# A change to a kernel

A Trainium2 kernel in raw Bass. Each change is traced through the code before it is run; then its result is given, and at the end why.

## The inputs

From the reference program:

~~~python
D_MODEL = 1024
BATCH = 1
SEQ = 512
DEPTH = 2
N_MIXERS = 2
N_HEADS = 8
QK_NOPE_DIM = 128
QK_ROPE_DIM = 64
V_HEAD_DIM = 128
Q_LORA_RANK = 512
KV_LORA_RANK = 256
ROPE_THETA = 10000.0
Q_BLOCK = 128
POOL_WINDOWS = (2, 4, 8, 16)
N_POOL_GROUPS = len(POOL_WINDOWS)
POOL_GROUP_DIM = D_MODEL // N_POOL_GROUPS
D_FF_DENSE = 2688
N_EXPERTS = 8
TOP_K = 2
D_FF_EXPERT = 1344
MOE_BLOCK = 256
RMS_EPS = 1e-6
N_MLA_LAYERS = (DEPTH + 1) // 2
N_POOL_LAYERS = DEPTH // 2
kernel_name = "hybrid_mla_pool_moe_decoder"
_drawn_inputs = setup_inputs
def setup_inputs(seed: int = 0) -> dict:
    key = jax.random.key(seed)
    ks = iter(jax.random.split(key, 32))
    def w(shape, fan_in):
        return jax.random.normal(next(ks), shape, jnp.float32) * (fan_in ** -0.5)
    def gain(shape):
        return 1.0 + 0.05 * jax.random.normal(next(ks), shape, jnp.float32)
    LA, LB = N_MLA_LAYERS, N_POOL_LAYERS
    x = jax.random.normal(next(ks), (BATCH, SEQ, D_MODEL), jnp.float32)
    positions = (jnp.arange(SEQ, dtype=jnp.int32)[None, :]
                 + jax.random.randint(next(ks), (BATCH, 1), 0, 1024, dtype=jnp.int32))
    return {
        "x": x,
        "positions": positions,
        "attn_norm": gain((DEPTH, D_MODEL)),
        "ffn_norm": gain((DEPTH, D_MODEL)),
        "mla_w_down": w((LA, D_MODEL, Q_LORA_RANK + KV_LORA_RANK + QK_ROPE_DIM), D_MODEL),
        "mla_q_norm": gain((LA, Q_LORA_RANK)),
        "mla_w_uq": w((LA, Q_LORA_RANK, N_HEADS * (QK_NOPE_DIM + QK_ROPE_DIM)), Q_LORA_RANK),
        "mla_kv_norm": gain((LA, KV_LORA_RANK)),
        "mla_w_ukv": w((LA, KV_LORA_RANK, N_HEADS * (QK_NOPE_DIM + V_HEAD_DIM)), KV_LORA_RANK),
        "mla_w_o": w((LA, N_HEADS * V_HEAD_DIM, D_MODEL), N_HEADS * V_HEAD_DIM),
        "pool_w": w((LB, N_POOL_GROUPS, POOL_GROUP_DIM, POOL_GROUP_DIM), POOL_GROUP_DIM),
        "pool_scale": gain((LB, D_MODEL)),
        "ffn_w_gate": w((LA, D_MODEL, D_FF_DENSE), D_MODEL),
        "ffn_w_up": w((LA, D_MODEL, D_FF_DENSE), D_MODEL),
        "ffn_w_down": w((LA, D_FF_DENSE, D_MODEL), D_FF_DENSE),
        "moe_router": w((LB, D_MODEL, N_EXPERTS), D_MODEL),
        "moe_w_gate": w((LB, N_EXPERTS, D_MODEL, D_FF_EXPERT), D_MODEL),
        "moe_w_up": w((LB, N_EXPERTS, D_MODEL, D_FF_EXPERT), D_MODEL),
        "moe_w_down": w((LB, N_EXPERTS, D_FF_EXPERT, D_MODEL), D_FF_EXPERT),
        "final_norm": gain((D_MODEL,)),
    }
def setup_inputs(seed=0):
    import zlib
    import numpy as np
    out = dict(_drawn_inputs(seed))
    spreads = {}
    factors = {'mla_q_norm': 2.741}
    for name, (base, spread) in spreads.items():
        noise = np.random.default_rng([zlib.crc32(name.encode()), seed]).standard_normal(out[name].shape)
        drawn = base * np.exp(spread * noise) if base else spread * noise
        out[name] = __import__('jax').numpy.asarray(drawn.astype(out[name].dtype))
    for name, factor in factors.items():
        out[name] = (out[name] * factor).astype(out[name].dtype)
    return out
~~~

## The kernel

This version passes the check below. Parts that the changes do not touch are left out, as marked.

~~~python
from contextlib import ExitStack
import concourse.bass as bass
import numpy as np
from concourse import mybir
F32 = mybir.dt.float32
F32R = mybir.dt.float32r
BF16 = mybir.dt.bfloat16
I32 = mybir.dt.int32
ACT = mybir.ActivationFunctionType
ALU = mybir.AluOpType
AX = mybir.AxisListType
P = 128
D = 1024
S = 512
T = S // P
KD = D // P
H = 8
NOPE = 128
ROPE = 64
# ... lines 20 to 23 left out
FF = 2688
FT = FF // P
FG = 3
FI = FT // FG
E = 8
FE = 1344
FEF = FE // P
FTAIL = FE - FEF * P
WINDOWS = (2, 4, 8, 16)
WMAX = max(WINDOWS)
GD = D // len(WINDOWS)
EPS = 1e-6
# ... lines 36 to 47 stand in the diff
UNIT = 1024
SLOTS = 8
STAGES = 8
STAGES_OWN = 6
class plan_weights:
    def __init__(self):
        self.at = {}
        flat = []
        def add(name, slots, stages, twice=()):
            for j, (slot, stage) in enumerate(zip(slots, stages)):
                flat.append(((name, j), slot, stage, 2 if j in twice else 1))
        add("down", range(8), (0, 1, 2, 3, 4, 5, 0, 1))
        for _ in range(H // 2):
            add("pair", (0, 1, 2), (2, 3, 4))
        add("wo", (3, 4, 5, 6, 7, 0, 1, 2), (5, 0, 1, 2, 3, 4, 5, 0))
# ... lines 63 to 73 stand in the diff
            back = n - last[stage] if stage in last else None
            last[stage] = n
            seen.setdefault(place, []).append((n, uses[stage], back, slot, stage))
        for place, times in seen.items():
            inner = 4 if place[0] == "step" else 1
            backs = [b for _, _, b, _, _ in times if b is not None]
            n0, u0, _, slot, stage = times[0]
            dn, du = (times[1][0] - n0, times[1][1] - u0) if len(times) > 1 else (0, 0)
            jn, ju = (times[inner][0] - n0, times[inner][1] - u0) if len(times) > inner else (0, 0)
            if place[0] == "tail":
                dn = du = 0
            self.at[place] = (n0, u0, dn, du, jn, ju, min(backs) if backs else None, slot, stage)
    def unit(self, name, j, i=0, job=0):
        n0, _, dn, _, jn, _, _, _, _ = self.at[name, j]
        return i * dn + job * jn + n0
    def landed(self, name, j, i=0, job=0):
        _, u0, _, du, _, ju, _, _, _ = self.at[name, j]
        return (i * du + job * ju + u0) * 16
    def back(self, name, j):
        return self.at[name, j][6]
    def slot(self, name, j):
        return self.at[name, j][7]
    def stage(self, name, j):
        return self.at[name, j][8]
def trunk(nc, a, out):
    plan = plan_weights()
    with ExitStack() as ctx:
        def sb(name, shape, dt=F32):
            return ctx.enter_context(nc.sbuf_tensor(name, shape, dt))
        def sem(name):
            return ctx.enter_context(nc.semaphore(name))
        bank = [ctx.enter_context(nc.psum_tensor(f"bank{b}", [P, 512], F32)) for b in range(8)]
        w_hi = sb("w_hi", [P, SLOTS, UNIT], F32R)
        w_lo = sb("w_lo", [P, SLOTS, UNIT], F32R)
        stage_own = sb("stage_own", [P, STAGES_OWN, UNIT])
        big_hi = sb("big_hi", [P, 8 * S], F32R)
        big_lo = sb("big_lo", [P, 8 * S], F32R)
        act_hi_mem = sb("act_hi_mem", [P, 6 * S], F32R)
        act_lo_mem = sb("act_lo_mem", [P, 6 * S], F32R)
        h = sb("h", [P, T, D])
        scratch = sb("scratch", [P, 9216])
        cos_t = sb("cos_t", [P, T, ROPE])
        sin_t = sb("sin_t", [P, T, ROPE])
        ident = sb("ident", [P, P])
        ident_b = sb("ident_b", [P, P], BF16)
        causal = sb("causal", [P, P], BF16)
        ones_b = sb("ones_b", [P, P], BF16)
        before_b = sb("before_b", [P, P], BF16)
        zeros = sb("zeros", [P, P])
# ... lines 123 to 128 stand in the diff
        rms = sb("rms", [P, 24])
        neg_max = sb("neg_max", [P, 8])
        row_sum = sb("row_sum", [P, 8])
        row_inv = sb("row_inv", [P, 8])
        picked = sb("picked", [P, T, E], BF16)
        gate0 = sb("gate0", [P, T])
        gate1 = sb("gate1", [P, T])
        dest = sb("dest", [P, 2 * T], I32)
        table = sb("table", [1, 32], I32)
        posi = sb("posi", [P, T], I32)
        iota_e = sb("iota_e", [P, E])
# ... lines 140 to 150 stand in the diff
        xn = view(0, T * D, T)
        junk = view(4096, 1024)
        cn = view(5120, 1792, 2)
        krope_tmp = view(6912, 128, 2)
        gain_c = view(7040, QR + KVR)
        freq = view(5120, ROPE // 2)
        posf = view(5152, T)
        angle, turns, folded, over = (view(5184 + P * n, P, T) for n in range(4))
        trig_arg = view(7808, 384).rearrange("p (a t n) -> p a t n", a=3, t=T)
        gain = view(8192, D)
        qn = view(0, 1024, 2)
        kn = view(1024, 1024, 2)
        v_nat = view(2048, 1024, T)
        qrT = view(3072, 512)
        qr_nat = view(3584, 512)
        rope_tmp = view(4096, 1024, 2)
        probs = view(5120, 2560, 2)
        probsT = view(7680, 1280)
        f_silu = view(4096, 1024, 2)
        f_act = view(5120, 1024, 2)
        xnT = view(5120, 1024, 8)
        pscale = view(6144, 1024)
        ptmp = view(7168, 512)
        route = view(7168, 1024)
        stage_more = view(0, 2048, 2)
# ... lines 176 to 183 stand in the diff
        fjunk = view(6144, 1024)
        def stage(s):
            return stage_own[:, s, :] if s < STAGES_OWN else stage_more[:, s - STAGES_OWN, :]
        xbuf = nc.dram_tensor("xbuf", (XROWS, D), F32, kind="Internal").ap()
        ybuf = nc.dram_tensor("ybuf", (JMAX * C, D), F32, kind="Internal").ap()
        landed = [sem(f"landed{s}") for s in range(STAGES)]
        x_landed = [sem(f"x_landed{t}") for t in range(T)]
        gain_landed = sem("gain_landed")
# ... lines 192 to 208 left out
        weight_lo = sem("weight_lo")
# ... lines 210 to 213 left out
        xn_ready = sem("xn_ready")
# ... lines 215 to 244 left out
        gu_done = sem("gu_done")
        silu_ready = sem("silu_ready")
        prod_ready = sem("prod_ready")
        act_hi = sem("act_hi")
        act_lo = sem("act_lo")
# ... lines 250 to 256 left out
        logits_done = sem("logits_done")
        chosen = sem("chosen")
        exp_gate = sem("exp_gate")
# ... lines 260 to 268 stand in the diff
        h_final = sem("h_final")
        out_ready = sem("out_ready")
        block = ctx.enter_context(nc.Block())
        gains = {"attn0": a["attn_norm"][0:1], "ffn0": a["ffn_norm"][0:1], "attn1": a["attn_norm"][1:2],
                 "ffn1": a["ffn_norm"][1:2], "final": a["final_norm"].rearrange("(o d) -> o d", o=1)}
# ... lines 274 to 278 left out
        m_gate, m_up = (a[n][0].rearrange("e (k p) n -> e p k n", p=P) for n in ("moe_w_gate", "moe_w_up"))
        m_down = a["moe_w_down"][0]
        @block.sync
# ... lines 282 to 288 stand in the diff
                    sp.dma_start(dst, src).then_inc(landed[s], 16)
            def cols(st, k, n):
                return st[:, 0:k * n].rearrange("p (k n) -> p k n", k=k)
            def x_in(t):
                sp.dma_start(h[:, t, :], a["x"][0, t * P:(t + 1) * P, :]).then_inc(x_landed[t], 16)
            def rows(name, k):
                load(name, k, lambda st: [(st[:, 0:rows_of[name].shape[1]], rows_of[name][k * P:(k + 1) * P, :])])
# ... lines 296 to 305 left out
            with sp.Fori(0, H // 2) as pair:
# ... lines 307 to 324 left out
            sp.wait_ge(routed, 1)
            sp.wait_ge(scattered, 16 * 2 * T)
            jobs = sp.value_load(table[0:1, 0:1], min_val=E, max_val=JMAX)
            with sp.Fori(0, jobs) as job:
                e = sp.value_load(table[0:1, bass.ds(job + 1, 1)], min_val=0, max_val=E - 1)
                e_next = sp.value_load(table[0:1, bass.ds(job + 2, 1)], min_val=0, max_val=E - 1)
                def columns(w, ee, off):
                    return w[bass.ds(ee, 1), :, :, bass.ds(off, P)].rearrange("o p k n -> p (o k) n")
                def down_rows(off, n=P):
                    return m_down[bass.ds(e, 1), bass.ds(off, n), :].rearrange("o p n -> p (o n)")
                with sp.Fori(0, (FEF - 2) // 2) as i:
                    for s in range(2):
                        off = i * (2 * P) + s * P
                        load("step", 3 * s, lambda st: [(st, down_rows(off))], i, job)
                        load("step", 3 * s + 1, lambda st: [(cols(st, 8, P), columns(m_gate, e, off + 2 * P))], i, job)
                        load("step", 3 * s + 2, lambda st: [(cols(st, 8, P), columns(m_up, e, off + 2 * P))], i, job)
                load("tail", 0, lambda st: [(st, down_rows((FEF - 2) * P))], 0, job)
                load("tail", 1, lambda st: [(cols(st, 8, P)[:, :, q * FTAIL:(q + 1) * FTAIL],
                                             expert_cols(w, e, FEF, FTAIL)) for q, w in enumerate((m_gate, m_up))], 0, job)
                load("tail", 2, lambda st: [(st, down_rows((FEF - 1) * P))], 0, job)
# ... lines 345 to 350 stand in the diff
        def _(pool):
            steps = [0]
            def link(ins):
# ... lines 354 to 357 left out
            pool.dma_start(gain, gains["attn0"].partition_broadcast(P).rearrange("p o d -> p (o d)")).then_inc(gain_landed, 16)
            pool.dma_start(posi[:, :], a["positions"].rearrange("o (t p) -> p (o t)", p=P),
                           allow_slow_non_contiguous=True).then_inc(pos_landed, 16)
            pool.dma_start(freq, a["rope_freq"].partition_broadcast(P).rearrange("p o d -> p (o d)")
                           ).then_inc(freq_landed, 16)
            pool.dma_start(gain_c[:, 0:QR], a["mla_q_norm"].partition_broadcast(P).rearrange("p o d -> p (o d)")
                           ).then_inc(gainc_landed, 16)
            pool.dma_start(gain_c[:, QR:], a["mla_kv_norm"].partition_broadcast(P).rearrange("p o d -> p (o d)")
# ... lines 366 to 396 left out
            for n, w in enumerate(WINDOWS):
# ... lines 398 to 400 left out
                    link(g.affine_select(out=m[:, n, :], in_=m[:, n, :], compare_op=ALU.is_ge, fill=0.0, base=w - 1,
                                         pattern=[[-1, width]], channel_multiplier=1))
                link(g.tensor_tensor(band[:, n, 0:P], band[:, n, 0:P], ident[:, :], ALU.subtract))
# ... lines 404 to 410 stand in the diff
                               ).then_inc(zero_stored, 16)
            pool.wait_ge(pv_done, H)
            pool.wait_ge(pT_dve, H)
            pool.wait_ge(xn_ready, T)
            pool.dma_start(gain, gains["ffn0"].partition_broadcast(P).rearrange("p o d -> p (o d)")).then_inc(gain_landed, 16)
            pool.wait_ge(xn_ready, 2 * T)
            pool.dma_start(gain, gains["attn1"].partition_broadcast(P).rearrange("p o d -> p (o d)")).then_inc(gain_landed, 16)
            pool.dma_start(pscale, a["pool_scale"].partition_broadcast(P).rearrange("p o d -> p (o d)")
# ... lines 419 to 426 stand in the diff
                pool.indirect_dma_start(out=xbuf, out_offset=bass.IndirectOffsetOnAxis(ap=dest[:, c:c + 1], axis=0),
                                        in_=xn[:, c % T, :], in_offset=None).then_inc(scattered, 16)
            pool.wait_ge(scattered, 16 * 2 * T)
            pool.sem_inc(yn_free, 1)
            pool.dma_start(xg, xbuf[0:C, :].rearrange("(k p) n -> p k n", p=CH)).then_inc(xg_landed, 16)
            jobs = pool.value_load(table[0:1, 0:1], min_val=E, max_val=JMAX)
            with pool.Fori(0, jobs) as job:
                pool.wait_ge(xT_done, job + 1)
                pool.dma_start(xg, xbuf[bass.ds(job * C + C, C), :].rearrange("(k p) n -> p k n", p=CH)
                               ).then_inc(xg_landed, 16)
                pool.wait_ge(y_ready, job + 2)
                pool.dma_start(ybuf[bass.ds(job * C, C), :].rearrange("(k p) n -> p k n", p=CH), yn
# ... lines 439 to 446 stand in the diff
                for k in range(2):
                    pool.indirect_dma_start(out=y_in[:, 2 * (t % 2) + k, :], out_offset=None, in_=ybuf,
                                            in_offset=bass.IndirectOffsetOnAxis(ap=dest[:, k * T + t:k * T + t + 1], axis=0)
                                            ).then_inc(y_gathered[t % 2], 16)
        @block.scalar
        def _(act):
# ... lines 453 to 458 left out
            def split(name, j, i=0, job=0, n=UNIT, parts=P):
                st, sl = plan.stage(name, j), plan.slot(name, j)
                act.wait_ge(landed[st], plan.landed(name, j, i, job))
                s.copy(w_hi[0:parts, sl, 0:n], stage(st)[0:parts, 0:n]).then_inc(weight_hi, 1)
# ... lines 463 to 475 left out
            def c_std_of(t):
                if t < T - 1:
                    act.wait_ge(c_done, t + 1)
                else:
                    act.wait_ge(down_freed, KD)
# ... lines 481 to 486 left out
            def c_hi(t):
# ... lines 488 to 490 left out
                s.copy(ckvT_hi[:, :, tok], bank[3][:, 0:2 * P].rearrange("p (k n) -> p k n", k=2)).then_inc(cT_hi, 1)
# ... lines 492 to 513 left out
            def attention(pair, following):
# ... lines 515 to 520 left out
                def exps(hd):
                    for qb in range(T):
                        n = (qb + 1) * P
                        at = qb * (qb + 1) // 2 * P
                        col = 4 * hd + qb
                        act.wait_ge(max_ready, pair * 8 + col + 1)
                        s.activation(probs[:, hd, at:at + n], bank[col][:, 0:n], ACT.Exp, bias=neg_max[:, col:col + 1],
                                     accum_out=row_sum[:, col:col + 1]).then_inc(exp_ready, 1)
                def turned(hd):
# ... lines 530 to 533 left out
                    s.copy(probsT[:, 896:1280], bank[4 * hd + 2][:, 0:384]).then_inc(pT_act, 1)
                def head_out(hd):
                    act.wait_ge(pv_done, pair * 2 + hd + 1)
                    s.copy(oT_hi[:, bass.ds(pair * 2 + hd, 1), :], bank[4 * hd + 3][:, :].unsqueeze(1)).then_inc(o_hi, 1)
# ... lines 538 to 558 left out
            def ffn_act(i, j):
                act.wait_ge(gu_done, i * FG + j + 1)
                s.activation(f_silu[:, j % 2, :], bank[2 * (j % 2)][:, :], ACT.Silu).then_inc(silu_ready, 1)
                act.wait_ge(prod_ready, i * FG + j + 1)
                s.copy(f_hi[:, j, :], f_act[:, j % 2, :]).then_inc(act_hi, 1)
            def ffn(i, following):
                ffn_act(i, 0)
                for j in range(4, 9):
                    split("ffn", j, i)
# ... lines 568 to 570 left out
            with act.Fori(0, FI - 1) as i:
                ffn(i, lambda: [split("ffn", j, i + 1) for j in range(4)])
            ffn(FI - 1, lambda: [split("pool", j) for j in range(2)])
            for t in range(T):
                act.wait_ge(h_ffn, 8 * (FI - 1) + 4 + t + 1)
                norm_std(2 * T + t, t)
# ... lines 577 to 584 stand in the diff
            for t in range(T):
                act.wait_ge(h_mix, t + 1)
                norm_std(3 * T + t, t)
                if t:
                    rows_T(t - 1)
# ... lines 590 to 637 stand in the diff
                s.activation(rms[:, t:t + 1], sumsq[:, t:t + 1], ACT.Sqrt, bias=eps_t[:, 0:1]).then_inc(std_ready, 1)
                act.wait_ge(out_ready, t + 1)
                act.dma_start(out[0, t * P:(t + 1) * P, :], final[:, t % 2, :]).then_inc(out_stored[t % 2], 16)
# ... lines 641 to 643 left out
        def _(pe):
            t_ = nc.tensor
            def mm3(dst, st_hi, st_lo, mv_hi, mv_lo, start, stop, check=False):
                t_.matmul(dst, st_lo, mv_hi, start=start, stop=False, skip_group_check=check)
                t_.matmul(dst, st_hi, mv_lo, start=False, stop=False, skip_group_check=check)
                return t_.matmul(dst, st_hi, mv_hi, start=False, stop=stop, skip_group_check=check)
            def weights(name, j, i=0, job=0):
                pe.wait_ge(weight_lo, plan.unit(name, j, i, job) + 1)
                return plan.slot(name, j)
            def transposes(src, banks):
                for k in range(8):
                    last = t_.transpose(bank[banks[k // 4]][:, k % 4 * P:k % 4 * P + P], src[:, k * P:(k + 1) * P], ident[:, :])
                return last
            def norm_T(q, t):
                pe.wait_ge(xn_ready, q + 1)
# ... lines 659 to 664 left out
            def down(t):
# ... lines 666 to 669 left out
                def part(k, half):
                    lo, hi = ((0, QR), (QR, DOWN))[half]
                    sl = weights("down", k)
# ... lines 673 to 700 left out
            def attention(pair):
                sl = [weights("pair", j, pair) for j in range(3)]
# ... lines 703 to 744 left out
                def scores(hd):
# ... lines 746 to 748 left out
                    for qb in range(T):
                        dst, n = bank[4 * hd + qb], (qb + 1) * P
# ... lines 751 to 754 left out
                def turn(hd):
                    for qb in range(T):
                        pe.wait_ge(probs_ready, pair * 8 + 4 * hd + qb + 1)
                        at = qb * (qb + 1) // 2 * P
                        for kb in range(qb + 1):
                            col = (qb - kb) * P + (256 if kb == 3 else 0)
# ... lines 761 to 781 left out
            def project(t):
# ... lines 783 to 785 left out
                def part(k, half):
                    sl = weights("wo", k)
# ... lines 788 to 803 left out
            with pe.Fori(0, FI) as i:
                for j in range(FG):
                    if j == 2:
                        pe.wait_ge(prod_ready, i * FG + 1)
                    for q in range(2):
                        sl = weights("ffn", 2 * j + q, i)
# ... lines 810 to 812 left out
                    last.then_inc(gu_done, 1)
                sl = [weights("ffn", 2 * FG + j, i) for j in range(FG)]
                pe.wait_ge(act_lo, i * FG + 2)
                for half in range(2):
                    at = slice(512 * half, 512 * half + 512)
                    for j in range(FG):
                        if j == 2 and half == 0:
                            pe.wait_ge(act_lo, i * FG + 3)
# ... lines 821 to 828 left out
            pe.wait_ge(xn_ready, 3 * T)
            for d in range(KD):
# ... lines 831 to 833 left out
                dst = bank[d % 4]
# ... lines 835 to 837 left out
                for t in range(1, T):
                    n = P + WMAX if t < T - 1 else P
                    last = t_.matmul(dst[:, t * P:t * P + n], chunk[t], band[:, g, 0:n], start=False, stop=t == T - 1,
                                     skip_group_check=True)
                last.then_inc(z_done, 1)
            def mix(t):
                if t >= 2:
                    pe.wait_ge(h_mix, t - 1)
                for g in range(4):
                    sl = weights("pool", g // 2)
# ... lines 848 to 853 left out
            def logits(t):
                norm_T_at = 2 * T + t
                pe.wait_ge(xn_ready, 3 * T + t + 1)
# ... lines 857 to 866 left out
            pe.wait_ge(z_lo, KD)
# ... lines 868 to 873 left out
            for t in range(T):
                for c in range(t + 1):
                    last = t_.matmul(bank[3][:, t * E:(t + 1) * E], (before_b if c == t else ones_b)[:, :], picked[:, c, :],
                                     start=c == 0, stop=c == t)
            for c in range(T):
                last = t_.matmul(bank[3][:, T * E:(T + 1) * E], ones_b[:, :], picked[:, c, :], start=c == 0, stop=c == T - 1)
            last.then_inc(rank_done, 1)
            def x_T(at):
                pe.wait_ge(xg_landed, at * 16)
                for k in range(KD):
                    b, k0 = ((1, 0), (7, 3), (3, 6))[k // 3]
                    for q in range(2):
# ... lines 886 to 950 stand in the diff
                    for k in range(KD):
                        last = t_.transpose(bank[4 + 2 * q + k // 4][0:CH, k % 4 * P:k % 4 * P + P], yT[:, k, q * CH:(q + 1) * CH],
# ... lines 953 to 955 left out
        def _(dve):
# ... lines 957 to 962 left out
            def split(name, j, i=0, job=0, n=UNIT, parts=P):
                st, sl = plan.stage(name, j), plan.slot(name, j)
                dve.wait_ge(weight_hi, plan.unit(name, j, i, job) + 1)
                v.tensor_tensor(w_lo[0:parts, sl, 0:n], stage(st)[0:parts, 0:n], w_hi[0:parts, sl, 0:n],
                                ALU.subtract).then_inc(weight_lo, 1)
# ... lines 968 to 984 left out
            def norm_rows(q, t):
                dve.wait_ge(std_ready, q + 1)
                col = q if q < 4 * T else q - 4 * T
                link(v.reciprocal(rms[:, col:col + 1], rms[:, col:col + 1]))
                dve.wait_ge(gain_landed, 16 * (q // T + 1))
                v.scalar_tensor_tensor(xn[:, t, :], h[:, t, :], rms[:, col:col + 1], gain, ALU.mult, ALU.mult
                                       ).then_inc(xn_ready, 1)
# ... lines 992 to 998 left out
            def rotate(out_, tmp, q, heads, t):
                n = len(range(*t.indices(T)))
                shape = [P, n, heads, ROPE]
                half = [P, n, heads, ROPE // 2]
# ... lines 1003 to 1020 left out
            def latents_lo(t):
# ... lines 1022 to 1026 left out
                v.tensor_tensor(ckvT_lo[:, :, tok], bank[3][:, 0:2 * P].rearrange("p (k n) -> p k n", k=2),
                                ckvT_hi[:, :, tok], ALU.subtract).then_inc(cT_lo, 1)
# ... lines 1029 to 1050 left out
            dve.sem_inc(o_lo, 2)
            def attention(pair, following, first):
# ... lines 1053 to 1071 left out
                v.tensor_tensor(qr_nat, qr_nat, rope_tmp[:, 0, :], ALU.add).then_inc(proj_dve, 1)
                dve.wait_ge(proj_done, pair * 7 + 6)
                v.tensor_copy(kn[:, 1, :], bank[6][:, :]).then_inc(proj_dve, 1)
                def softmax(hd):
                    def largest(qb):
                        col = 4 * hd + qb
                        dve.wait_ge(scores_done, pair * 8 + col + 1)
                        v.tensor_reduce(neg_max[:, col:col + 1], bank[col][:, 0:(qb + 1) * P], AX.X, ALU.max, negate=True
                                        ).then_inc(max_ready, 1)
                    def divide(qb):
                        col = 4 * hd + qb
                        at, n = qb * (qb + 1) // 2 * P, (qb + 1) * P
                        dve.wait_ge(exp_ready, pair * 8 + col + 1)
                        v.reciprocal(row_inv[:, col:col + 1], row_sum[:, col:col + 1]).then_inc(inv_ready, 1)
                        dve.wait_ge(inv_ready, pair * 8 + col + 1)
                        v.tensor_scalar(probs[:, hd, at:at + n], probs[:, hd, at:at + n], row_inv[:, col:col + 1], None,
                                        ALU.mult).then_inc(probs_ready, 1)
# ... lines 1089 to 1099 left out
                def head_out(hd):
                    dve.wait_ge(o_hi, pair * 2 + hd + 1)
                    at = bass.ds(pair * 2 + hd, 1)
                    v.tensor_tensor(oT_lo[:, at, :], bank[4 * hd + 3][:, :].unsqueeze(1), oT_hi[:, at, :],
                                    ALU.subtract).then_inc(o_lo, 1)
# ... lines 1105 to 1133 left out
            def ffn_act(i, j):
                n = i * FG + j + 1
                dve.wait_ge(silu_ready, n)
                v.tensor_tensor(f_act[:, j % 2, :], f_silu[:, j % 2, :], bank[2 * (j % 2) + 1][:, :], ALU.mult
                                ).then_inc(prod_ready, 1)
                dve.wait_ge(act_hi, n)
                v.tensor_tensor(f_lo[:, j, :], f_act[:, j % 2, :], f_hi[:, j, :], ALU.subtract).then_inc(act_lo, 1)
            def ffn(i, following):
# ... lines 1142 to 1146 left out
                for half in range(2):
                    following(half)
                    at = slice(512 * half, 512 * half + 512)
                    for t in range(T):
                        dve.wait_ge(ffn_done, i * 8 + 4 * half + t + 1)
                        v.tensor_tensor(h[:, t, at], bank[4 + t][:, :], h[:, t, at], ALU.add).then_inc(h_ffn, 1)
# ... lines 1153 to 1157 left out
            for d in range(KD):
                dve.wait_ge(z_hi, d + 1)
                v.tensor_tensor(zT_lo[:, d, :], bank[d % 4][:, :], zT_hi[:, d, :], ALU.subtract).then_inc(z_lo, 1)
# ... lines 1161 to 1163 left out
            def add_mix(t):
                dve.wait_ge(mix_done, t + 1)
                for half in range(2):
                    at = slice(512 * half, 512 * half + 512)
                    link(v.tensor_tensor(ptmp, bank[4 + 2 * (t % 2) + half][:, :], pscale[:, at], ALU.mult))
                    last = v.tensor_tensor(h[:, t, at], h[:, t, at], ptmp, ALU.add)
                    if half == 0:
                        link(last)
                last.then_inc(h_mix, 1)
            dve.wait_ge(pscale_landed, 16)
# ... lines 1174 to 1180 stand in the diff
            def tab(n, width=T * E):
                return route[:, n * 32:n * 32 + width]
            def by_expert(n):
# ... lines 1184 to 1188 left out
            logit, eq, first, second, spare = (by_expert(n) for n in range(5))
            best = [tab(5 + n, T) for n in range(4)]
            index, ends, starts, tmp8, count = (tab(9 + n, E) for n in range(5))
# ... lines 1192 to 1209 left out
            v.tensor_tensor(picked[:, :, :], first, second, ALU.add).then_inc(chosen, 1)
# ... lines 1211 to 1217 left out
            for more in range(2, -(-S // C)):
                link(v.scalar_tensor_tensor(starts, count, float(more * C), starts, ALU.is_gt, ALU.add))
            link(v.tensor_copy(ends, starts))
            for shift in (1, 2, 4):
                link(v.tensor_copy(tmp8, ends))
                link(v.tensor_tensor(ends[:, shift:], tmp8[:, shift:], tmp8[:, 0:E - shift], ALU.add))
            link(v.tensor_tensor(starts, ends, starts, ALU.subtract))
            link(v.tensor_scalar(starts, starts, float(C), None, ALU.mult))
            link(v.tensor_tensor(spare, bank[3][:, 0:T * E].rearrange("p (t e) -> p t e", t=T), per_expert(starts), ALU.add))
            for n, onehot in enumerate((first, second)):
                link(v.tensor_tensor(eq, onehot, spare, ALU.mult))
                link(v.tensor_reduce(place_f[:, n * T:(n + 1) * T], eq, AX.X, ALU.add))
            link(v.tensor_copy(dest[:, :], place_f))
            link(v.tensor_copy(job_end, ends[0:1, :].unsqueeze(1).broadcast_to([1, 16, E])))
            link(v.tensor_copy(job_no, iota_j[0:1, :].unsqueeze(2).broadcast_to([1, 16, E])))
            link(v.tensor_tensor(job_end, job_end, job_no, ALU.is_le))
            link(v.tensor_reduce(job_exp, job_end, AX.X, ALU.add))
# ... lines 1235 to 1267 stand in the diff
                                            ALU.mult, ALU.add))
                v.scalar_tensor_tensor(h[:, t, :], y_in[:, 2 * (t % 2) + 1, :], gate1[:, t:t + 1], h[:, t, :],
                                       ALU.mult, ALU.add).then_inc(h_final, 1)
                dve.wait_ge(std_ready, 4 * T + t + 1)
                link(v.reciprocal(rms[:, t:t + 1], rms[:, t:t + 1]))
                dve.wait_ge(gain_landed, 16 * 5)
                if t >= 2:
                    dve.wait_ge(out_stored[t % 2], 16 * (t // 2))
                v.scalar_tensor_tensor(final[:, t % 2, :], h[:, t, :], rms[:, t:t + 1], gain, ALU.mult, ALU.mult
# ... lines 1277 to 1292 left out
~~~

## The check

Each version is built for the chip and then run in the instruction-level simulator with its race detector on. The run must end, and the outputs must be finite and agree with the reference within bounds. A version can fail by a data race, a semaphore race, a deadlock, NaN or inf, wrong values, a read of memory that it has not written, or a refusal by the build. The simulator fills memory that was never written with NaN and refuses most reads of bytes that still belong to an earlier tile.

## Change 1, to the kernel above

~~~diff
--- before.py
+++ after.py
@@ -36,12 +36,14 @@
 SCALE = (NOPE + ROPE) ** -0.5
 NEG = -1e30
 THETA = 10000.0
-C = 160
+C = 144
 CH = C // 2
 JMAX = E + 2 * S // (C + 1)
 XROWS = (JMAX + 1) * C
-ZP = 120
+ZP = CH
 MACTS = FEF + 1
+AHEAD = 8
+JUNITS = 3 * FEF + 2
 ROUND = 1.5 * 2.0 ** 23
 TWO_PI = (6.28125, 0.00193500518798828125, 2 * np.pi - 6.28125 - 0.00193500518798828125)
 PI_IN = 3.1415925
@@ -63,11 +65,12 @@
         for _ in range(FI):
             add("ffn", (0, 1, 2, 3, 0, 1, 4, 5, 6), (0, 1, 2, 3, 4, 5, 0, 1, 2))
         add("pool", (7, 2), (3, 4))
-        add("pre", (0, 1, 3, 4), (5, 0, 1, 2))
+        self.split = len(flat)
+        add("pre", (None,) * 4, (2, 3, 4, 5))
         for _ in range(3):
             for _ in range((FEF - 2) // 2):
-                add("step", (2, 0, 1, 5, 3, 4), range(6))
-            add("tail", (2, 6, 5, 7, 0, 1, 3, 4), range(8), twice=(1,))
+                add("step", (None,) * 6, range(6))
+            add("tail", (None,) * 8, (0, 1, 6, 7, 2, 3, 4, 5), twice=(1,))
         last, uses, seen = {}, [0] * STAGES, {}
         for n, (place, slot, stage, dmas) in enumerate(flat):
             uses[stage] += dmas
@@ -123,6 +126,7 @@
         band = sb("band", [P, 4, P + WMAX])
         band0 = sb("band0", [P, 4, WMAX])
         krT = sb("krT", [P, S])
+        e_act = sb("e_act", [P, 2, C])
         router = sb("router", [P, KD, E])
         eps_t = sb("eps_t", [P, 1])
         sumsq = sb("sumsq", [P, 24])
@@ -140,11 +144,9 @@
         iota_j = sb("iota_j", [1, 16])
         hnT_hi, hnT_lo = (m[:, :].rearrange("p (k s) -> p k s", k=8) for m in (big_hi, big_lo))
         oT_hi, oT_lo, zT_hi, zT_lo = hnT_hi, hnT_lo, hnT_hi, hnT_lo
-        xT_hi, xT_lo = (m[:, 0:KD * C].rearrange("p (k s) -> p k s", k=KD) for m in (big_hi, big_lo))
         cqT_hi, cqT_lo = (m[:, 0:4 * S].rearrange("p (k s) -> p k s", k=4) for m in (act_hi_mem, act_lo_mem))
         ckvT_hi, ckvT_lo = (m[:, 4 * S:6 * S].rearrange("p (k s) -> p k s", k=2) for m in (act_hi_mem, act_lo_mem))
         f_hi, f_lo = (m[:, 0:FG * S].rearrange("p (k s) -> p k s", k=FG) for m in (act_hi_mem, act_lo_mem))
-        e_hi, e_lo = (m[:, 0:2 * C].rearrange("p (k s) -> p k s", k=2) for m in (act_hi_mem, act_lo_mem))
         def view(at, n, k=None):
             v = scratch[:, at:at + n]
             return v if k is None else v.rearrange("p (k n) -> p k n", k=k)
@@ -176,8 +178,8 @@
         yn = scratch[0:CH, 2048:4096].rearrange("p (k n) -> p k n", k=2)
         xg = scratch[0:CH, 4096:6144].rearrange("p (k n) -> p k n", k=2)
         yT = view(6144, KD * C, KD)
-        e_silu = view(7424, 2 * C, 2)
-        e_act = view(7424 + 2 * C, 2 * C, 2)
+        xT = view(6144 + KD * C, KD * C, KD)
+        e_silu = krT[:, 0:2 * C].rearrange("p (k n) -> p k n", k=2)
         e_up = e_silu[:, 1, :]
         y_in = view(0, 4096, 4)
         final = view(4096, 2048, 2)
@@ -260,9 +262,8 @@
         rank_done = sem("rank_done")
         routed = sem("routed")
         xT_done = sem("xT_done")
-        xT_hi_ready = sem("xT_hi_ready")
-        xT_lo_ready = sem("xT_lo_ready")
-        y_done = sem("y_done")
+        xT_ready = sem("xT_ready")
+        expert_used = sem("expert_used")
         yT_ready = sem("yT_ready")
         y_nat_done = sem("y_nat_done")
         y_ready = sem("y_ready")
@@ -282,7 +283,11 @@
         def _(sp):
             def load(name, j, pieces, i=0, job=0):
                 back = plan.back(name, j)
-                if back is not None:
+                if name in ("step", "tail"):
+                    sp.wait_ge(expert_used, plan.unit(name, j, i, job) - (back - 1) + (AHEAD - plan.split))
+                elif name == "pre":
+                    sp.wait_ge(weight_lo, plan.split)
+                elif back is not None:
                     sp.wait_ge(weight_lo, plan.unit(name, j, i, job) - (back - 1))
                 s = plan.stage(name, j)
                 for dst, src in pieces(stage(s)):
@@ -345,6 +350,9 @@
                 load("tail", 3, lambda st: [(st[0:FTAIL, :], down_rows(FEF * P, FTAIL))], 0, job)
                 for j, (w, f) in enumerate(((m_gate, 0), (m_up, 0), (m_gate, 1), (m_up, 1))):
                     load("tail", 4 + j, lambda st: [(cols(st, 8, P), expert_cols(w, e_next, f))], 0, job)
+            for q in range(2):
+                sp.wait_ge(landed[plan.stage("pre", 2 + q)],
+                           jobs * (16 * plan.at["tail", 6 + q][5]) + plan.landed("pre", 2 + q))
             for done in out_stored:
                 sp.wait_ge(done, 16 * T // 2)
         @block.gpsimd
@@ -404,7 +412,7 @@
                 link(g.tensor_tensor(band0[:, n, :], band0[:, n, :], ident[:, 0:WMAX], ALU.subtract))
             pool.sem_inc(consts_ready, 1)
             pool.wait_ge(down_freed, KD)
-            half = XROWS // 2
+            half = (JMAX + 1) // 2 * C
             for rows in (xbuf[0:half, :], xbuf[half:, :], ybuf[E * C:, :]):
                 pool.dma_start(rows.rearrange("(p r) (c n) -> p (r c) n", p=ZP, n=P),
                                zeros[0:ZP, :].unsqueeze(1).broadcast_to([ZP, rows.shape[0] // ZP * (D // P), P])
@@ -419,8 +427,6 @@
                            ).then_inc(pscale_landed, 16)
             pool.wait_ge(xn_ready, 3 * T)
             pool.dma_start(gain, gains["ffn1"].partition_broadcast(P).rearrange("p o d -> p (o d)")).then_inc(gain_landed, 16)
-            pool.wait_ge(xn_ready, 4 * T)
-            pool.dma_start(gain, gains["final"].partition_broadcast(P).rearrange("p o d -> p (o d)")).then_inc(gain_landed, 16)
             pool.wait_ge(routed, 1)
             pool.wait_ge(zero_stored, 48)
             for c in range(2 * T):
@@ -439,8 +445,7 @@
                                ).then_inc(y_stored, 16)
                 pool.wait_ge(y_stored, job * 16 + 16)
                 pool.sem_inc(yn_free, 1)
-            pool.wait_ge(weight_lo, jobs * plan.at["tail", 0][4] + plan.unit("step", 0))
-            pool.nop(nofuse=True)
+            pool.dma_start(gain, gains["final"].partition_broadcast(P).rearrange("p o d -> p (o d)")).then_inc(gain_landed, 16)
             for t in range(T):
                 if t >= 2:
                     pool.wait_ge(h_final, t - 1)
@@ -577,8 +582,6 @@
             for d in range(KD):
                 act.wait_ge(z_done, d + 1)
                 s.copy(zT_hi[:, d, :], bank[d % 4][:, :]).then_inc(z_hi, 1)
-            for j in range(4):
-                split("pre", j)
             def rows_T(t):
                 act.wait_ge(xnT_done, 2 * T + t + 1)
                 s.copy(xnT[:, 0:4, :], bank[0][:, :].rearrange("p (k n) -> p k n", k=4)).then_inc(xnT_hi, 1)
@@ -590,48 +593,32 @@
             rows_T(T - 1)
             act.wait_ge(chosen, 1)
             s.activation(gate1[:, :], gate1[:, :], ACT.Exp).then_inc(exp_gate, 1)
-            def x_high(at):
-                act.wait_ge(xT_done, at)
-                for b, k0, k1 in ((1, 0, 3), (7, 3, 6), (3, 6, 8)):
-                    last = s.copy(xT_hi[:, k0:k1, :], bank[b][:, 0:(k1 - k0) * C].rearrange("p (k n) -> p k n", n=C))
-                last.then_inc(xT_hi_ready, 1)
             act.wait_ge(routed, 1)
-            x_high(1)
             act.sem_inc(y_ready, 1)
             jobs = act.value_load(table[0:1, 0:1], min_val=E, max_val=JMAX)
             with act.Fori(0, jobs) as job:
-                def step(f, par, before, after):
-                    act.wait_ge(gu_done, job * MACTS + f + (FT + 1))
+                used = job * JUNITS + AHEAD
+                def silu(par, count):
+                    act.wait_ge(expert_used, used + count)
                     s.activation(e_silu[:, par, :], bank[2 * par][:, 0:C], ACT.Silu).then_inc(silu_ready, 1)
-                    before()
-                    act.wait_ge(prod_ready, job * MACTS + f + (FT + 1))
-                    s.copy(e_hi[:, par, :], e_act[:, par, :]).then_inc(act_hi, 1)
-                    after()
+                silu(0, 2)
                 with act.Fori(0, (FEF - 2) // 2) as i:
-                    for q in range(2):
-                        step(i * 2 + q, q, lambda: split("step", 3 * q, i, job),
-                             lambda: [split("step", 3 * q + r, i, job) for r in (1, 2)])
-                step(FEF - 2, 0, lambda: split("tail", 0, 0, job), lambda: split("tail", 1, 0, job))
-                step(FEF - 1, 1, lambda: split("tail", 2, 0, job),
-                     lambda: [split("tail", 3, 0, job, parts=FTAIL), split("tail", 4, 0, job)])
-                act.wait_ge(gu_done, job * MACTS + (FT + MACTS))
+                    silu(1, i * 6 + 4)
+                    silu(0, i * 6 + 7)
+                silu(1, JUNITS - 4)
+                act.wait_ge(expert_used, used + (JUNITS - 2))
+                act.wait_ge(prod_ready, job * MACTS + (FT + MACTS - 1))
                 s.activation(e_silu[0:FTAIL, 0, :], bank[0][0:FTAIL, 0:C], ACT.Silu)
                 s.copy(e_up[0:FTAIL, :], bank[0][FTAIL:P, 0:C]).then_inc(silu_ready, 1)
-                x_high(job + 2)
-                act.wait_ge(prod_ready, job * MACTS + (FT + MACTS))
-                s.copy(e_hi[0:FTAIL, 0, :], e_act[0:FTAIL, 0, :]).then_inc(act_hi, 1)
-                split("tail", 5, 0, job)
-                act.wait_ge(y_done, job + 1)
+                act.wait_ge(expert_used, used + JUNITS)
                 for b, k0, k1 in ((4, 0, 3), (5, 3, 6), (6, 6, 8)):
                     last = s.copy(yT[:, k0:k1, :], bank[b][:, 0:(k1 - k0) * C].rearrange("p (k n) -> p k n", n=C))
                 last.then_inc(yT_ready, 1)
-                split("tail", 6, 0, job)
                 act.wait_ge(y_nat_done, job + 1)
                 act.wait_ge(yn_free, job + 1)
                 for b in range(4):
                     last = s.copy(yn[:, b // 2, (b % 2) * 512:(b % 2) * 512 + 512], bank[4 + b][0:CH, :])
                 last.then_inc(y_ready, 1)
-                split("tail", 7, 0, job)
             for t in range(T):
                 act.wait_ge(h_final, t + 1)
                 link(s.activation(fjunk, h[:, t, :], ACT.Square, scale=D ** -0.5, accum_out=sumsq[:, t:t + 1]))
@@ -886,65 +873,56 @@
                         col = (k - k0) * C + q * CH
                         last = t_.transpose(bank[b][:, col:col + CH], xg[:, q, k * P:(k + 1) * P], ident[0:CH, 0:CH])
                 last.then_inc(xT_done, 1)
+            def landed_unit(name, j, i=0, job=0):
+                st = plan.stage(name, j)
+                pe.wait_ge(landed[st], plan.landed(name, j, i, job))
+                return stage(st)
+            def columns(dst, w):
+                for k in range(KD):
+                    last = t_.matmul(dst[:, 0:C], w[:, k * P:(k + 1) * P], xT[:, k, :], start=k == 0, stop=k == KD - 1)
+                return last.then_inc(expert_used, 1)
             def gate_up(name, j, par, i=0, job=0):
                 for q in range(2):
-                    sl = weights(name, j + q, i, job)
-                    for k in range(KD):
-                        last = mm3(bank[2 * par + q][:, 0:C], w_hi[:, sl, k * P:(k + 1) * P], w_lo[:, sl, k * P:(k + 1) * P],
-                                   xT_hi[:, k, :], xT_lo[:, k, :], k == 0, k == KD - 1)
-                last.then_inc(gu_done, 1)
-            def down_tile(name, j, par, f_done, i=0, job=0, first=False, final=False):
-                pe.wait_ge(act_lo, f_done)
-                sl = weights(name, j, i, job)
+                    columns(bank[2 * par + q], landed_unit(name, j + q, i, job))
+            def down_tile(name, j, par, prod, i=0, job=0, first=False, final=False):
+                pe.wait_ge(prod_ready, prod)
+                w = landed_unit(name, j, i, job)
                 n = FTAIL if final else P
                 for k in range(KD):
                     col = k % 3 * C
-                    last = mm3(bank[4 + k // 3][:, col:col + C], w_hi[0:n, sl, k * P:(k + 1) * P], w_lo[0:n, sl, k * P:(k + 1) * P],
-                               e_hi[0:n, par, :], e_lo[0:n, par, :], first and k % 3 == 0, final, check=True)
-                return last
+                    last = t_.matmul(bank[4 + k // 3][:, col:col + C], w[0:n, k * P:(k + 1) * P], e_act[0:n, par, :],
+                                     start=first and k % 3 == 0, stop=final, skip_group_check=True)
+                last.then_inc(expert_used, 1)
             pe.wait_ge(routed, 1)
+            pe.sem_inc(expert_used, AHEAD)
             x_T(1)
-            pe.wait_ge(xT_hi_ready, 1)
-            pe.wait_ge(xT_lo_ready, 1)
+            pe.wait_ge(xT_ready, 1)
             gate_up("pre", 0, 0)
             jobs = pe.value_load(table[0:1, 0:1], min_val=E, max_val=JMAX)
             with pe.Fori(0, jobs) as job:
                 acts = job * MACTS + FT
-                pe.wait_ge(weight_lo, job * plan.at["tail", 0][4] + plan.unit("step", 0))
+                turns = (FEF - 2) // 2 - 1
                 for q in range(2):
-                    sl = plan.slot("pre", 2 + q)
-                    for k in range(KD):
-                        last = mm3(bank[2 + q][:, 0:C], w_hi[:, sl, k * P:(k + 1) * P], w_lo[:, sl, k * P:(k + 1) * P],
-                                   xT_hi[:, k, :], xT_lo[:, k, :], k == 0, k == KD - 1)
-                last.then_inc(gu_done, 1)
+                    st = plan.stage("pre", 2 + q)
+                    pe.wait_ge(landed[st], job * (16 * plan.at["tail", 6 + q][5]) + plan.landed("pre", 2 + q))
+                    columns(bank[2 + q], stage(st))
                 pe.wait_ge(y_ready, job + 1)
                 down_tile("step", 0, 0, acts + 1, 0, job, first=True)
-                pe.wait_ge(prod_ready, acts + 1)
                 gate_up("step", 1, 0, 0, job)
-                for_rest = (FEF - 2) // 2 - 1
-                with pe.Fori(0, for_rest) as i:
+                with pe.Fori(0, turns) as i:
                     down_tile("step", 3, 1, acts + i * 2 + 2, i, job)
-                    pe.wait_ge(prod_ready, acts + i * 2 + 2)
                     gate_up("step", 4, 1, i, job)
                     down_tile("step", 0, 0, acts + i * 2 + 3, i + 1, job)
-                    pe.wait_ge(prod_ready, acts + i * 2 + 3)
                     gate_up("step", 1, 0, i + 1, job)
-                down_tile("step", 3, 1, acts + (2 * for_rest + 2), for_rest, job)
-                pe.wait_ge(prod_ready, acts + (2 * for_rest + 2))
-                gate_up("step", 4, 1, for_rest, job)
+                down_tile("step", 3, 1, acts + (2 * turns + 2), turns, job)
+                gate_up("step", 4, 1, turns, job)
                 down_tile("tail", 0, 0, acts + FEF - 1, 0, job)
-                pe.wait_ge(prod_ready, acts + FEF - 1)
-                sl = weights("tail", 1, 0, job)
-                for k in range(KD):
-                    last = mm3(bank[0][:, 0:C], w_hi[:, sl, k * P:(k + 1) * P], w_lo[:, sl, k * P:(k + 1) * P],
-                               xT_hi[:, k, :], xT_lo[:, k, :], k == 0, k == KD - 1)
-                last.then_inc(gu_done, 1)
+                columns(bank[0], landed_unit("tail", 1, 0, job))
                 pe.wait_ge(prod_ready, acts + FEF)
                 x_T(job + 2)
                 down_tile("tail", 2, 1, acts + FEF, 0, job)
-                down_tile("tail", 3, 0, acts + MACTS, 0, job, final=True).then_inc(y_done, 1)
-                pe.wait_ge(xT_hi_ready, job + 2)
-                pe.wait_ge(xT_lo_ready, job + 2)
+                down_tile("tail", 3, 0, acts + MACTS, 0, job, final=True)
+                pe.wait_ge(xT_ready, job + 2)
                 gate_up("tail", 4, 0, 0, job)
                 pe.wait_ge(yT_ready, job + 1)
                 for q in range(2):
@@ -1174,7 +1152,6 @@
             for t in range(T):
                 add_mix(t)
                 norm_rows(3 * T + t, t)
-                split("pre", t)
                 if t:
                     rows_T(t - 1)
             rows_T(T - 1)
@@ -1235,33 +1212,26 @@
             link(v.tensor_scalar(job_exp, job_exp, float(E - 1), None, ALU.min))
             link(v.tensor_copy(table[0:1, 0:1], ends[0:1, E - 1:E]))
             v.tensor_copy(table[0:1, 1:17], job_exp).then_inc(routed, 1)
-            def x_low(at):
-                dve.wait_ge(xT_hi_ready, at)
+            def x_out(at):
+                dve.wait_ge(xT_done, at)
                 for b, k0, k1 in ((1, 0, 3), (7, 3, 6), (3, 6, 8)):
-                    last = v.tensor_tensor(xT_lo[:, k0:k1, :], bank[b][:, 0:(k1 - k0) * C].rearrange("p (k n) -> p k n", n=C),
-                                           xT_hi[:, k0:k1, :], ALU.subtract)
-                last.then_inc(xT_lo_ready, 1)
-            x_low(1)
+                    last = v.tensor_copy(xT[:, k0:k1, :], bank[b][:, 0:(k1 - k0) * C].rearrange("p (k n) -> p k n", n=C))
+                last.then_inc(xT_ready, 1)
+            x_out(1)
             dve.wait_ge(routed, 1)
             jobs = dve.value_load(table[0:1, 0:1], min_val=E, max_val=JMAX)
             with dve.Fori(0, jobs) as job:
-                def step(f, par, before, after, n=P):
-                    up = bank[2 * par + 1][:, 0:C] if n == P else e_up[0:n, :]
+                def product(f, par):
                     dve.wait_ge(silu_ready, job * MACTS + f + (FT + 1))
-                    v.tensor_tensor(e_act[0:n, par, :], e_silu[0:n, par, :], up, ALU.mult).then_inc(prod_ready, 1)
-                    before()
-                    dve.wait_ge(act_hi, job * MACTS + f + (FT + 1))
-                    v.tensor_tensor(e_lo[0:n, par, :], e_act[0:n, par, :], e_hi[0:n, par, :], ALU.subtract
-                                    ).then_inc(act_lo, 1)
-                    after()
-                with dve.Fori(0, (FEF - 2) // 2) as i:
+                    v.tensor_tensor(e_act[:, par, :], e_silu[:, par, :], bank[2 * par + 1][:, 0:C], ALU.mult
+                                    ).then_inc(prod_ready, 1)
+                with dve.Fori(0, FEF // 2) as i:
                     for q in range(2):
-                        step(i * 2 + q, q, lambda: split("step", 3 * q, i, job),
-                             lambda: [split("step", 3 * q + r, i, job) for r in (1, 2)])
-                step(FEF - 2, 0, lambda: split("tail", 0, 0, job), lambda: split("tail", 1, 0, job))
-                step(FEF - 1, 1, lambda: split("tail", 2, 0, job),
-                     lambda: [split("tail", 3, 0, job, parts=FTAIL), split("tail", 4, 0, job)])
-                step(FEF, 0, lambda: x_low(job + 2), lambda: [split("tail", j, 0, job) for j in (5, 6, 7)], n=FTAIL)
+                        product(i * 2 + q, q)
+                dve.wait_ge(silu_ready, job * MACTS + (FT + MACTS))
+                v.tensor_tensor(e_act[0:FTAIL, 0, :], e_silu[0:FTAIL, 0, :], e_up[0:FTAIL, :], ALU.mult
+                                ).then_inc(prod_ready, 1)
+                x_out(job + 2)
             for t in range(T):
                 dve.wait_ge(y_gathered[t % 2], 32 * (t // 2 + 1))
                 link(v.scalar_tensor_tensor(h[:, t, :], y_in[:, 2 * (t % 2), :], gate0[:, t:t + 1], h[:, t, :],
~~~

### Trace

1. Hunks in order.
- Constants: C=144, CH=72, JMAX=8+1024//145=15, XROWS=2304, ZP=72, AHEAD=8, JUNITS=32.
- Plan: `self.split`; "pre", "step" and "tail" lose slots; "pre" takes stages 2 to 5; tail stages become 0,1,6,7,2,3,4,5.
- Buffers: new `e_act`; `xT` in scratch; `e_silu` in `krT`; hi/lo views of x and e dropped.
- Semaphores: `xT_ready`, `expert_used` in; `xT_hi_ready`, `xT_lo_ready`, `y_done` out.
- Sync: new load waits and two closing waits on `landed`.
- Pool: zero-fill split, "final" gain moved behind the job loop, weight wait removed.
- Scalar: expert splits and `x_high` removed; silu waits on `expert_used`.
- Tensor: plain fp32 matmuls straight from the stages.
- Vector: `split("pre")` and low halves removed; `x_out` copies xT.

2. Zero fill. `half` is 8*144=1152 rows, so both xbuf pieces give 1152/72=16 rows per partition. `ybuf[E*C:]` has 7*144=1008 rows, 14 per partition. All divide, and three DMAs still give 48.

3. Space. Large tensors: w 65536, stage_own 24576, big 32768, act 24576, h 16384, scratch 36864, together 200704 bytes. cos/sin 2048, ident through zeros 2048, band pair 2560, krT 2048, e_act 1152, router 256 bring 210816. The small tensors add about 660, giving 211476. The Trainium skill on SBUF leaves about 208 KiB, 212992. It fits by about 1.5 KB, and rounding the few tiny tensors up to 32 bytes does not use that.

4. Does the unit order match consumption? flat gives pre 0-3, four turns of step 0-5, tail 0-7: 32 per job. Tensor consumes pre0, pre1, then per job pre2, pre3 (2), steps (24), tail 0,1,2,3 (4), tail 4,5 (2). Next job's "pre" 2,3 are tail 6,7. Each unit increments `expert_used` once, through `columns` or `down_tile`. The order is the same.

5. Load waits. With split=93, step 0 in job 0 is unit 97; min back is 6, so the wait is 97-5+(8-93)=7, met once `pe.sem_inc(expert_used, AHEAD)` ran. Step 2 is unit 99: wait 9, pre0 consumed, the true last user of stage 2. Step 5: 12, pre3. At i=1 step 0 waits 13, which is step 0 of i=0. In job 1 step 0 (unit 129) waits 39, one more than tail 1's count 38: tail 2 consumed, later than necessary but not dependent on this load. Tail 2 has only backs of 32: job 0 waits 7, job 1 its own predecessor. Tail 4 to 7 have back 8, step 2 to 5 of i=3. No cycle appears. "pre" waits for `weight_lo` 93, all earlier splits, so both readers of every stage are done.

6. Landing counts. Stage 4 gets 4+1=5 uses per job, so `job * (16 * 5) + landed("pre", 2)` names pre2 in job 0 and tail 6 of job 0 in job 1. Stage 1 gets 4+2=6, tail 1 counted twice for two DMAs. A later load to one stage starts only after the former was consumed, so no partial count can be filled by another DMA. The last tail 6,7 are waited for by sync.

7. Scalar thresholds, job 0, used=8. silu(0,2): pre0,pre1. i=0: 4 is pre3; 7 is step 2. i=3: 22 and 25, f=7 and f=8. JUNITS-4=28 is step 5 of i=3, f=9. 30 is tail 1. 32 is tail 3, when banks 4 to 6 are complete. In job 1 the base is 40, and 2+32+8=42 is exactly tail 5 of job 0. All name the intended matmul.

8. Can e_silu be overwritten early? Silu of f=2 needs gate_up after `down_tile("step", 0, ...)`, which waited for product f=0. For the tail, scalar writes half 1 through `e_up`; it waits for `job * MACTS + (FT + MACTS - 1)`, 31, which is product f=9. Next job's f=0 and f=1 follow tail 3, which waited for 32. `krT` holds 512 columns against 288 used, and its attention readers precede on tensor.

9. e_act reuse: product f=3 waits silu f=3, which follows gate_up step 4, issued after down step 3 read f=1. f=10 follows tail 0 reading f=8. The PSUM page of the Trainium skill says matmuls start and complete in program order, so the later increment covers the earlier reads.

10. Banks. x_T writes 1, 7, 3 after product f=9 (`acts + FEF`); bank 7's former scalar reader is covered by `y_ready` job+1. Vector reads those banks while tensor works on 4 to 6. The y transposes into bank 7 follow `xT_ready`; next job's columns into 3 do too. Bank 2's last reader was f=9. gate_up tail 4 into bank 0 follows product 11, behind scalar's copy. Widest column of x_T and the down tiles is 288+144=432. Down: start only at k%3==0 clears the bank, k%3 of 1,2 then overwrite, as the `has_written` rule gives.

11. xT occupies 7296 to 8448. Does it hit `route` (7168 to 8192) and `gain` (8192 on)? x_out(1) waits for `xT_done`, after tensor waited for `routed`, the vector engine's last route use. The ffn1 gain readers are earlier vector instructions. The "final" gain DMA follows the loop, whose last `y_ready` wait comes after tensor's tail 4 reads of xT and the y transposes. Five gain DMAs still match `16 * 5`. x_out(job+2) overwrites xT after `xT_done`, behind columns of tail 1, its last reader in that job.

12. The removed pool wait guarded y_in (0 to 4096) against stages 6 and 7. Tail 2,3 are read by tensor before the y transposes, hence before the last `y_ready`; `y_stored` covers yn. The removed `xn_ready` 4T wait is implied by `routed`.

13. Operands. Stage, xT and e_act are fp32 on both sides, so no mixed dtypes; the final tile uses 64 partitions of both operands, exactly those loaded and written. The tail product's SBUF inputs both start at partition 0. Precision is not lowered against three F32R products.

14. Routing: more ranges over 2,3; four tiles of 144 cover 512. Jobs at most 15, table index at most 16, xbuf rows end at 2304. Lines 1211 to 1217 and the pre loads are left out.

15. Weighing: no fault was met. The riskiest access is xT laid over `gain`, closed by the final gain DMA standing behind `pool.wait_ge(y_ready, job + 2)`; next is the thin SBUF margin. The forecast is a pass.

Verdict before the run: it passes the check (chance of passing: 86 in 100).

### Result

The version passed the check.

## Why change 1 passed

A near version failed with a semaphore race:

~~~text
SemaphoreRace: The program ends on core 0 but no engine of the core is ordered after these semaphore increments. Wait for each on core 0 before the program ends (a plain Pool drain also waits for Pool's own DMAs):
  semaphore $104 landed4: SP (I-361) (incremented it to 880)
  semaphore $105 landed5: SP (I-365) (incremented it to 816)
~~~

From that version to this one:

~~~diff
--- before.py
+++ after.py
@@ -351,4 +351,7 @@
                 for j, (w, f) in enumerate(((m_gate, 0), (m_up, 0), (m_gate, 1), (m_up, 1))):
                     load("tail", 4 + j, lambda st: [(cols(st, 8, P), expert_cols(w, e_next, f))], 0, job)
+            for q in range(2):
+                sp.wait_ge(landed[plan.stage("pre", 2 + q)],
+                           jobs * (16 * plan.at["tail", 6 + q][5]) + plan.landed("pre", 2 + q))
             for done in out_stored:
                 sp.wait_ge(done, 16 * T // 2)
~~~

The weakest place is the end of the program. The last job still loads `tail` 6 and 7, the weights of a next job that never comes. In the first kernel `split("tail", 6, 0, job)` and `split("tail", 7, 0, job)` on the scalar queue waited on `landed` in every job. The change removes them, and the tensor queue waits for these units only at the top of a following job.

The closing sync loop replaces that wait. The near version lacks it and fails on exactly `landed4`, at 880, and `landed5`, at 816. Stage 4 has 15 uses through `pre` 2, so 240, and 80 per job; stage 5 has 11 uses, so 176, and 80 per job. Eight jobs give 880 and 816, the values the added line waits for: `jobs * (16 * plan.at["tail", 6 + q][5]) + plan.landed("pre", 2 + q)`.

The deciding rule comes from the message: some engine must be ordered after every DMA's semaphore increment before the program ends. The DMA page of the Trainium skill says that only the full count means the data landed. What the unawaited loads would do on a chip was not run.

Inside the loop, `expert_used` guards each stage's reuse, and the units are consumed in load order.

The trace in hindsight. The forecast was right. Step 6 decided it: it counts five uses of stage 4 per job, follows `pre` 2 into `tail` 6, and ends with "The last tail 6,7 are waited for by sync", which names the closing loop, the only lines the near version lacked. It treats this as a count check and does not name the end-of-program rule; step 15 ranks xT over `gain` as the riskier place.



The pass settles the doubt over the thin SBUF margin, 211476 bytes of about 208 KiB. Step 14 names the left-out lines, 1211 to 1217 and the `pre` loads.

To carry over. When a change removes the consumer that waited for a prefetch issued in every loop trip, check the last trip's prefetch: some engine must still be ordered after its full semaphore increment before the program ends.
